# A change to a kernel

A Trainium2 kernel in raw Bass. Each change is traced through the code before it is run; then its result is given, and at the end why.

## The inputs

From the reference program:

~~~python
D_MODEL = 1024
BATCH = 1
SEQ = 256
DEPTH = 1
DEC_BATCH = 8
DEC_SEQ = 1
PAST_LEN = 1024
PAGE_SIZE = 128
H_A = 8
DH_A = 64
Q_BLOCK = 128
FORGET_BIAS = 7.0
H_B = 4
DK_B = 64
DV_B = 128
GLA_RANK = 16
GLA_TAU = 16.0
GLA_CHUNK = 64
N_EXPERTS = 32
TOP_K = 4
D_FF = 1024
SWIGLU_LIMIT = 7.0
SWIGLU_ALPHA = 1.702
MOE_BLOCK = 128
RMS_EPS = 1e-6
W_A = H_A * DH_A
WK_B = H_B * DK_B
WV_B = H_B * DV_B
IN_SIZES = (W_A, W_A, W_A, H_A, WK_B, WK_B, WV_B, WV_B, GLA_RANK, D_MODEL, D_MODEL)
D_IN = sum(IN_SIZES)
kernel_name = "fox_gla_parallel_moe_adaln_step"
_drawn_inputs = setup_inputs
def setup_inputs(seed: int = 0) -> dict:
    key = jax.random.key(seed)
    ks = jax.random.split(key, 40)
    n_pages = PAST_LEN // PAGE_SIZE
    n_phys = (DEC_BATCH * n_pages * 5) // 4
    f32 = jnp.float32
    def nrm(k, shape, scale):
        return jax.random.normal(k, shape, f32) * scale
    L = DEPTH
    d = D_MODEL
    inputs = {
        "x_prompt": nrm(ks[0], (BATCH, SEQ, d), 1.0),
        "x_sample": nrm(ks[1], (DEC_BATCH, DEC_SEQ, d), 1.0),
        "c_prompt": nrm(ks[2], (BATCH, d), 1.0),
        "c_sample": nrm(ks[3], (DEC_BATCH, d), 1.0),
        "cache_k": nrm(ks[4], (L, n_phys, PAGE_SIZE, H_A, DH_A), 1.0),
        "cache_v": nrm(ks[5], (L, n_phys, PAGE_SIZE, H_A, DH_A), 1.0),
        "cache_logf": jax.nn.log_sigmoid(FORGET_BIAS + nrm(ks[6], (L, n_phys, PAGE_SIZE, H_A), 1.0)),
        "state_gla": nrm(ks[7], (L, DEC_BATCH, H_B, DK_B, DV_B), 0.5),
        "page_table": jax.random.permutation(ks[8], n_phys)[:DEC_BATCH * n_pages]
                          .reshape(DEC_BATCH, n_pages).astype(jnp.int32),
        "g_mix": 1.0 + nrm(ks[9], (L, d), 0.01),
        "g_ffn": 1.0 + nrm(ks[10], (L, d), 0.01),
        "g_final": 1.0 + nrm(ks[11], (d,), 0.01),
        "w_ada": nrm(ks[12], (L, d, 6 * d), 0.5 * d ** -0.5),
        "b_ada": nrm(ks[13], (L, 6 * d), 0.01),
        "w_in": nrm(ks[14], (L, d, D_IN), d ** -0.5),
        "b_f": FORGET_BIAS + nrm(ks[15], (L, H_A), 0.5),
        "w_alpha": nrm(ks[16], (L, GLA_RANK, WK_B), GLA_RANK ** -0.5),
        "b_alpha": nrm(ks[17], (L, WK_B), 0.5),
        "g_gla": 1.0 + nrm(ks[18], (L, WV_B), 0.01),
        "w_branch": nrm(ks[19], (L, W_A + WV_B, d), W_A ** -0.5),
        "w_o": nrm(ks[20], (L, d, d), d ** -0.5),
        "w_router": nrm(ks[21], (L, d, N_EXPERTS), d ** -0.5),
        "b_router": nrm(ks[22], (L, N_EXPERTS), 0.01),
        "w_gu": nrm(ks[23], (L, N_EXPERTS, d, 2 * D_FF), d ** -0.5),
        "b_gu": nrm(ks[24], (L, N_EXPERTS, 2 * D_FF), 0.01),
        "w_d": nrm(ks[25], (L, N_EXPERTS, D_FF, d), D_FF ** -0.5),
        "b_d": nrm(ks[26], (L, N_EXPERTS, d), 0.01),
    }
    return inputs
def setup_inputs(seed=0):
    import zlib
    import numpy as np
    out = dict(_drawn_inputs(seed))
    spreads = {}
    factors = {'cache_k': 6.706,
     'cache_v': 5.467,
     'cache_logf': 200.0,
     'g_mix': 3.969,
     'g_ffn': 13.88,
     'g_final': 187.055,
     'g_gla': 30.05,
     'b_router': 24.821,
     'b_gu': 100.561,
     'b_d': 200.0}
    for name, (base, spread) in spreads.items():
        noise = np.random.default_rng([zlib.crc32(name.encode()), seed]).standard_normal(out[name].shape)
        drawn = base * np.exp(spread * noise) if base else spread * noise
        out[name] = __import__('jax').numpy.asarray(drawn.astype(out[name].dtype))
    for name, factor in factors.items():
        out[name] = (out[name] * factor).astype(out[name].dtype)
    return out
~~~

## The kernel

This version passes the check below. Parts that the changes do not touch are left out, as marked.

~~~python
from contextlib import ExitStack
import concourse.bass as bass
import numpy as np
from concourse import mybir
F32 = mybir.dt.float32
I32 = mybir.dt.int32
U32 = mybir.dt.uint32
ALU = mybir.AluOpType
ACT = mybir.ActivationFunctionType
AX_X = mybir.AxisListType.X
P = 128
D = 1024
# ... lines 13 to 23 left out
CAP = 64
PCAP = CAP - NS
# ... lines 26 to 29 left out
MAX_ROUNDS = -(-TP // PCAP)
# ... lines 31 to 35 left out
EXP_CLAMP = 80.0
QA, KA, VA, FA = 0, 512, 1024, 1536
QB, KB, VB = 1544, 1800, 2056
RB, ALR, GA, GB = 2568, 3080, 3096, 4120
TOK_TILES = [(0, 128), (128, 128), (256, 8)]
RING = ("ada0:0 ada1:1 qa:4 ada2:2 ada3:3 ka:5 K0:0 va:1 K1:2 fqk:3 K2:4 K3:0 vb:5 K4:2 rb:1 K5:4 K6:3 ga0:0 K7:5 "
        "ga1:2 ada4:4 ada5:1 ada6:3 V0:0 V1:5 V2:4 V3:1 state:3 gb0:0 V4:5 V5:4 V6:1 V7:2 ada7:5 gb1:4 ada8:1 ada9:2 "
        "ada10:3 ada11:5 wb0:0 wb1:1 wo0:2 wo1:3")
ITEMS = [pair.split(":")[0] for pair in RING.split()]
SLOT_OF = {pair.split(":")[0]: int(pair.split(":")[1]) for pair in RING.split()}
WIN = {"qa": (QA, 512), "ka": (KA, 512), "va": (VA, 512), "fqk": (QB, 512), "vb": (VB, 512),
       "rb": (RB, 512), "ga0": (GA, 512), "ga1": (GA + 512, 512), "gb0": (GB, 512), "gb1": (GB + 512, 512)}
SLOTS = 6
PLACES = 8
SLOT = 512 * KT
H2_BANKS = (0, 1, 7, 5)
LAST = ["gb1", "ada11", "wb0", "wb1", "wo0", "wo1"]
# ... lines 53 to 58 stand in the diff
            "b_alpha": (76, 2)}
N_VEC = 78
N_SMALL = 800
def decoder_step(nc, x_prompt, x_sample, c_prompt, c_sample, cache_k, cache_v, cache_logf, state_gla,
                 page_table, g_mix, g_ffn, g_final, w_ada, b_ada, w_in, b_f, w_alpha, b_alpha, g_gla,
                 w_branch, w_o, w_router, b_router, w_gu, b_gu, w_d, b_d,
                 y_prompt, y_sample, k_prompt, v_prompt, logf_prompt, gla_prompt,
                 k_sample, v_sample, logf_sample, gla_sample):
    with ExitStack() as ctx:
        def sb(name, shape, dt=F32):
            return ctx.enter_context(nc.sbuf_tensor(name, shape, dt))
        def sem(name):
            return ctx.enter_context(nc.semaphore(name))
        ps = ctx.enter_context(nc.psum_tensor("ps", [P, 8, 512], F32))
        ring = sb("ring", [P, SLOTS, SLOT])
        early = sb("early", [P, 2 * D + SLOT])
        zone = sb("zone", [P, 8656 + SLOT])
# ... lines 76 to 78 left out
        before = sb("before", [P, P])
        after = sb("after", [P, P])
        keep_s_le_t = sb("keep_s_le_t", [P, CH])
        slots_iota = sb("slots_iota", [P, PCAP])
# ... lines 83 to 87 left out
        modT = sb("modT", [P, 48, 9])
        gain1 = sb("gain1", [P, KT, 9])
        gain2 = sb("gain2", [P, KT, 9])
# ... lines 91 to 110 left out
        ALLP = slice(0, P)
        tok = part(early, ALLP, 0, 3, D)
# ... lines 113 to 130 left out
        past_lf = tok[:, 0, 0:512].rearrange("p (a j) -> p a j", j=PAGES)
        past_suffix = tok[:, 0, 512:1024].rearrange("p (a j) -> p a j", j=PAGES)
# ... lines 133 to 146 left out
        q_first = tok[:, :, :].rearrange("p a (b c) -> p (a b) c", c=WA)
# ... lines 148 to 152 left out
        kd_tok = tok[:, 0, 0:512].rearrange("p (i c k) -> p i c k", i=2, c=NCH)
        stack = tok[:, 1:3, :].rearrange("p a b -> p (a b)").rearrange("p (c h v) -> p c h v", c=NCH, h=HB)
# ... lines 155 to 164 left out
        xg = part(zone, ALLP, 2112, KT, 4, CAP)
# ... lines 166 to 170 left out
        b_gu_rows = part(zone, ALLP, 6208, 512)
        pick = part(zone, ALLP, 6720, 2, 4, PCAP)
        put = part(zone, ALLP, 7168, 3, 4, CAP)
        putT = part(zone, ALLP, 7936, 2, T)
        place = part(zone, ALLP, 8464, 3, NE)
        gates = part(zone, ALLP, 8560, 3, NE)
        w_r = part(attn_flat, ALLP, 0, KT, NE)
        b_d_sb = k_flat[0:NE, 0:D]
        gatesT = k_flat[0:NE, D:D + T]
        logitsT = gatesT
        sq_zone = part(zone, ALLP, 2112, 4, T)
        hidT = oT[:, :, :].rearrange("p a b -> p (a b)")[:, 0:KT * P].rearrange("p (k c) -> p k c", c=P)
        ye_tok = [v_tok[:, :, :].rearrange("p a b -> p (a b)"), gla_S[:, :, :, :].rearrange("p a b c -> p (a b c)")]
        oT_flat = oT[:, :, :].rearrange("p a b -> p (a b)")
        spare = {6: [[(gate_hid, 0, 2 * FF)], [(ye_tok[0], 0, FF), (ye_tok[1], FF, FF)]],
                 7: [[(zone, 0, 2 * FF)], [(oT_flat, 0, FF), (spare_1024, FF, FF)]]}
        def columns_in(homes, c):
# ... lines 188 to 193 stand in the diff
        def tiny(rows, *dims):
            off = at[0]
            at[0] += int(np.prod(dims))
            assert at[0] <= N_SMALL, at[0]
            return part(small, slice(0, rows), off, *dims)
        row_max = tiny(P, 16)
        row_sum = tiny(P, 16)
        ob_rms = row_sum[:, 0:12]
        row_inv = tiny(P, 16)
        b_last = tiny(P, 2 * NCH)
        la_new = tiny(P, 2, NS)
        qb_new = tiny(P, 2, NS, 2)
        s_new = tiny(P, HA, NS)
        f_diag = tiny(NS, HA, NS)
        f_new = tiny(P, HA, NS)
        dec_max = tiny(P, HA * NS)
# ... lines 210 to 254 left out
        vector_full, vector_free = sem("vector_full"), sem("vector_free")
# ... lines 256 to 262 left out
        def sig(name):
            if name not in named:
                named[name] = sem("s_" + name)
            return named[name]
        v_index, a_index, q_index = {}, {}, {}
# ... lines 268 to 310 left out
        def _(pe):
            def vector_bank(ahead=0):
                n = len(v_index) + ahead
                if n >= 3:
                    pe.wait_ge(vector_free, n - 2)
                return ps[:, 2 + n % 3, :]
            def vector_filled(ins, name):
                ins.then_inc(vector_full, 1)
                v_index[name] = len(v_index) + 1
# ... lines 320 to 327 left out
            def from_vector(name):
                pe.wait_ge(vector_free, v_index[name])
# ... lines 330 to 341 left out
            def turn_tokens(ks):
                for k in ks:
                    bank = vector_bank()
                    for t, (t0, tn) in enumerate(TOK_TILES):
                        ins = transpose(bank[:, t0:t0 + tn], tok[0:tn, t, feature_columns(k)])
# ... lines 347 to 391 left out
            def turn_modulation(n):
# ... lines 393 to 396 left out
                vector_filled(ins, f"modT{n}")
# ... lines 398 to 441 left out
            mod_flat = modT[:, :, :].rearrange("p a b -> p (a b)")
# ... lines 443 to 605 left out
            for s in range(11):
# ... lines 607 to 623 left out
                elif s in (1, 3, 4):
                    modulate(4, ps[:, 7, :], [{1: 0, 3: 1, 4: 2}[s]])
                elif s in (5, 7, 8):
# ... lines 627 to 737 left out
            def branch_tile(n, m):
# ... lines 739 to 743 left out
                if m == KT - 1:
                    freed[f"wb{n}"] = (vector_full, len(v_index))
            arrived(pe, "wb0")
            pe.wait_ge(sig("oT"), 1)
            for m in range(KT):
# ... lines 749 to 751 left out
                if m == 4:
# ... lines 753 to 755 left out
                    for k in range(KT):
                        rows = slice(NE * (k % 4), NE * (k % 4) + NE)
                        ins = pe.matmul(bank[rows, 0:9], w_r[:, k, :], modT[:, 24 + k, 0:9],
# ... lines 759 to 792 left out
            for m in range(KT):
# ... lines 794 to 799 left out
                    ins = pe.matmul(bank[:, 0:T], wo[m // 4][:, k, feature_columns(m % 4)], hT[:, k, :],
                                    start=(k == 0), stop=(k == KT - 1))
                vector_filled(ins, f"out{m}")
                if m % 4 == 3:
                    freed[f"wo{m // 4}"] = (vector_full, len(v_index))
                if m == 5:
                    raw_logits(range(4))
            raw_logits(range(4, KT - 1))
            pe.wait_ge(sig("sq_sum"), 1)
            token_squares(sq_sum, False)
            raw_logits(range(KT - 1, KT)).then_inc(routed("raw_full")[0], 1)
            pe.wait_ge(sig("x1_sq"), KT)
            token_squares(sq_zone[:, (KT - 1) % 4, :], True).then_inc(routed("x1_sums")[0], 1)
            pe.wait_ge(*routed("raw_taken"))
            for t, (t0, tn) in enumerate(TOK_TILES):
                ins = pe.matmul(ps[0:tn, 6, t * NE:(t + 1) * NE], raw_parts[:, t0:t0 + tn], row_in_32,
                                start=True, stop=True)
# ... lines 817 to 823 stand in the diff
                    ins = transpose(ps[:, H2_BANKS[n], k * P:(k + 1) * P], xT[:, 4 * g + k, t * P:(t + 1) * P])
                ins.then_inc(sig("h2_full"), 1)
            def gate_bias(par, banks):
                for c in banks:
                    for j in range(2):
                        rows = slice(NE * c, NE * c + NE)
# ... lines 830 to 850 stand in the diff
                pe.wait_ge(sig("read"), q * 10 + 3)
                for t, (t0, tn) in enumerate(TOK_TILES):
                    ins = transpose(ps[0:NE, 6, t0:t0 + tn], gates[0:tn, t, :])
                ins.then_inc(sig("bias_filled"), 1)
                pe.wait_ge(sig("bias_taken"), 1)
                for m in range(KT):
                    if m >= 2:
                        pe.wait_ge(sig("bias_taken"), m)
                    elif m == 1:
                        pe.wait_ge(sig("read"), q * 10 + 4)
                    pe.matmul(ps[:, 6 + m % 2, 0:T], b_d_sb[:, feature_columns(m)], gatesT,
                              start=True, stop=True).then_inc(sig("bias_filled"), 1)
                for g in range(2):
                    pe.wait_ge(sig("bias_taken"), KT + g)
                    for k in range(4):
                        n = VEC_ROWS["g_final"][0] + 4 * g + k
                        ins = pe.matmul(ps[:, 6 + g, feature_columns(k)], vecT[:, n:n + 1].to_broadcast([P, P]),
                                        ident[:, :], start=True, stop=True)
                    ins.then_inc(sig("bias_filled"), 1)
            def gather(q, cold):
                pe.wait_ge(sig("pick_ready"), q + 1)
                for i in range(KT // 2):
                    if i >= 2:
                        pe.wait_ge(sig("read"), q * 10 + (i - 1))
                    elif not cold:
                        pe.wait_ge(sig("read"), q * 10 + (i - 1))
                    bank = ps[:, 6 + i % 2, :]
                    for kk in range(2):
                        k = 2 * i + kk
                        for t in range(2):
                            ins = pe.matmul(bank[:, kk * 4 * PCAP:(kk + 1) * 4 * PCAP], tok[:, t, k * P:(k + 1) * P],
# ... lines 882 to 901 stand in the diff
                return places[slot]
            def gate_up(q, par, edge, cold, gone, half_by_half=False, between=None, by_tile=False, in_halves=False, units=False):
                n = q * 2 + par
                if not cold:
                    if par == 0:
                        pe.wait_ge(sig("rows_ready"), q + 1)
                    pe.wait_ge(sig("up_clipped" if half_by_half else "hid_ready"), n)
                    gate_bias(par, range(4))
                for k in range(KT):
                    order = (0, 2, 1, 3) if in_halves and k == KT - 1 else range(4)
                    in_spare = cold and edge and k >= KT - SPARES
                    if cold and edge and k == KT - SPARES:
                        pe.wait_ge(sig("spares_landed"), 16 * sum(len(h) for i in range(KT - SPARES, KT) for h in spare[i]))
                    if by_tile and not in_spare:
                        w = expert_slot("gu", k, q, par, edge, gone)[:, 0:2 * 2 * FF].rearrange("p (j c) -> p j c", j=2)
                    elif units and k == KT - 2:
                        pe.wait_ge(sig("units_landed"), 16 * sum(len(homes) for homes in unit.values()))
# ... lines 919 to 926 stand in the diff
                        for j in range(2):
                            cols = slice(c * 512, (c + 1) * 512)
                            if in_spare:
                                rows = columns_in(spare[k][j], c)
                            elif units and (j, k) in unit:
                                rows = columns_in(unit[j, k], c)
                            else:
                                rows = w[:, j, cols] if by_tile else w_two[j][:, k % 2, cols]
                            ins = pe.matmul(ps[64 * j:64 * j + CAP, c, :], xg[:, k, 2 * par + j, :], rows,
                                            start=False, stop=(k == KT - 1), skip_group_check=True)
                            if not by_tile and k % 2 == 1 and c == 3:
                                ins.then_inc(sig("spares_used" if units and (j, k) in unit else "slots_used"), 1)
                        if in_halves and k == KT - 1 and c == 2:
# ... lines 940 to 945 stand in the diff
                return slice((k // 4) * 4 * P + k % 4, (k // 4 + 1) * 4 * P, 4)
            def turn_last_hidden(rnd, q, n):
                if n < 3:
                    pe.wait_ge(sig("hid_half"), rnd * 3 + (n + 1))
                else:
                    pe.wait_ge(sig("hid_ready"), q * 2 + 2)
                if n < 2:
                    pe.wait_ge(sig("half_added"), rnd * 2 * KT + (KT + 7 + n))
                for k in range(2):
                    c0 = (n // 2) * 2 * P + k * P
                    ins = transpose(ps[:, 6 + n % 2, c0:c0 + P], hid[:, n * 2 * P + k:(n + 1) * 2 * P:2])
                ins.then_inc(sig("hid_turned" if n < 2 else "filled"), 1)
            def keep_busy(bank, n):
                for _ in range(n):
                    pe.matmul(ps[:, bank, 0:P], ones[:, :], ones[:, :], start=True, stop=True, skip_group_check=True)
            def turn_hidden(q, par, first, last_rnd=None, after_bias=False):
                pe.wait_ge(sig("hid_ready"), q * 2 + (par + 1))
                for g in range(2):
                    if last_rnd is not None:
                        pe.wait_ge(sig("half_added"), last_rnd * 2 * KT + (7 + g))
                    if par == 0 or first:
                        pe.wait_ge(sig("read"), q * 10 + (3 + 2 * par + g))
# ... lines 968 to 973 left out
                    ins.then_inc(sig("filled"), 1)
            def turn_put(q, last=False):
                pe.wait_ge(sig("put_ready"), q + 1)
                for par in range(2):
                    if last:
                        pe.wait_ge(sig("added"), q * KT + (par - 1 + KT))
                    else:
                        pe.wait_ge(sig("read"), q * 10 + (7 + par))
# ... lines 982 to 984 left out
                    ins.then_inc(sig("filled"), 1)
            def down(q, par, edge, cold, gone, rnd=0, in_rows=False):
                n = q * 2 + par
                if not cold:
                    pe.wait_ge(sig("ye_ready"), n)
                for k in range(KT):
# ... lines 991 to 993 left out
                    elif in_rows and kk % 2 == 0:
                        pe.wait_ge(sig("read"), q * 10 + (9 + kk // 2))
                    elif kk == 0:
                        pe.wait_ge(sig("read"), q * 10 + (5 + 2 * par + s))
# ... lines 998 to 1004 left out
                    elif in_rows or kk == 0:
# ... lines 1006 to 1016 left out
            def early_half(rnd, q):
                pe.wait_ge(sig("ye_ready"), (q - 1) * 2 + 1)
                for m in range(KT):
                    if m >= 2:
                        pe.wait_ge(sig("half_added"), rnd * 2 * KT + (m - 1))
                    else:
                        pe.wait_ge(sig("read"), q * 10 + (3 + m))
                    pe.matmul(ps[:, 6 + m % 2, 0:T], ye_tok[0][:, feature_columns(m)], putT[:, 0, :],
                              start=True, stop=True).then_inc(sig("half_summed"), 1)
            def half_products(rnd, q, blocks):
                for m in blocks:
                    if m >= 2:
                        pe.wait_ge(sig("half_added"), rnd * 2 * KT + (KT + m - 1))
                    else:
                        pe.wait_ge(sig("ye_ready"), q * 2 + 1)
                        pe.wait_ge(sig("read"), q * 10 + (7 + m))
                        if m == 0:
                            pe.wait_ge(sig("read"), q * 10 + 8)
# ... lines 1035 to 1055 left out
            def last_quad(rnd, q):
                def between(s):
                    if s == 0:
                        turn_put(q, True)
                    elif s == 1:
                        half_products(rnd, q, range(6))
                    elif s == 2:
# ... lines 1063 to 1079 left out
                for t in range(2):
                    final_turns(rnd, q, t)
                final_samples(rnd)
            def combine(q, pars=(0, 1)):
                pe.wait_ge(sig("ye_ready"), q * 2 + 2)
                pe.wait_ge(sig("read"), q * 10 + 10)
                for m in range(KT):
                    if m >= 2:
                        pe.wait_ge(sig("added"), q * KT + (KT + m - 1))
                    else:
                        pe.wait_ge(sig("read"), q * 10 + (15 + m))
                    for par in pars:
                        ins = pe.matmul(ps[:, 6 + m % 2, 0:T], ye_tok[par][:, feature_columns(m)], putT[:, par, :],
                                        start=(par == pars[0]), stop=(par == 1))
                    ins.then_inc(sig("summed"), 1)
            def quad(q, first, cold, gone, bias=False, units=False):
                if bias:
# ... lines 1097 to 1104 stand in the diff
                    down(q - 1, 1, False, False, gone)
                    turn_hidden(q, 0, first, after_bias=bias)
                    combine(q - 1)
                    gate_up(q, 1, False, False, gone)
                down(q, 0, False, cold, gone)
                turn_hidden(q, 1, first)
                turn_put(q)
                gather(q + 1, False)
            def one_round(rnd):
                q = rnd * QUADS
                cold = isinstance(rnd, int)
                if not cold:
                    pe.wait_ge(sig("added"), q * KT + KT)
# ... lines 1118 to 1124 stand in the diff
                quad(q, True, cold, gone)
                with pe.Fori(1, UNIT_QUAD) as i:
                    quad(q + i, False, False, gone)
                quad(q + UNIT_QUAD, False, False, GONE, units=cold)
                quad(q + BIAS_QUAD, False, False, GONE, bias=cold)
# ... lines 1130 to 1136 stand in the diff
            with pe.If(rounds > 1):
                with pe.Fori(1, rounds) as rnd:
                    one_round(rnd)
        @block.scalar
        def _(act):
            def dma(out, in_, name):
                act.dma_start(out, in_).then_inc(sig(name), 16)
            def row(vec, n, width=P):
                return vec[0].rearrange("(r p) -> r p", p=width)[0:n, :]
            dma(c_rows[0:1, :], c_prompt, "c_rows")
            dma(c_rows[1:9, :], c_sample, "c_rows")
            vectors = {"b_ada": b_ada, "g_mix": g_mix, "g_ffn": g_ffn, "g_gla": g_gla, "b_alpha": b_alpha}
            for name, (r0, n) in VEC_ROWS.items():
                if r0 >= 72:
                    dma(plain_rows[r0 - 72:r0 - 72 + n, :], row(vectors[name], n), "vec_rows")
                    continue
                src = row(vectors[name], n // 2, 2 * P) if name != "g_final" else g_final.rearrange("(r p) -> r p", p=2 * P)
# ... lines 1154 to 1161 left out
            def copy_out(dst, name, rows=P, cols=T, func=ACT.Copy, scale=1.0):
# ... lines 1163 to 1166 left out
                nc.scalar.activation(dst, src, func, scale=scale).then_inc(scalar_free, 1)
            def log1p_exp(x, ready, done):
# ... lines 1169 to 1171 left out
                nc.scalar.activation(x, x, ACT.Ln, bias=1.0).then_inc(sig(done), 1)
# ... lines 1173 to 1176 left out
            for t, (t0, tn) in enumerate(TOK_TILES):
                if t:
                    act.wait_ge(sig("ssq"), t)
                nc.scalar.activation(junk[0:tn, :], tok[0:tn, t, :], ACT.Square,
# ... lines 1181 to 1183 left out
            def take_rows(n, bank_no):
                act.wait_ge(sig(f"mod{n}_full"), 1)
                if n:
                    act.wait_ge(vector_full, v_index["o_past1" if n == 1 else "modT1"])
# ... lines 1188 to 1194 left out
            for k in range(1, KT, 2):
                nc.scalar.activation(hT[:, k, 0:TP], hT[:, k, 0:TP], ACT.Copy,
                                     scale=gain1[:, k, 0:1]).then_inc(sig("h_odd"), 1)
            for i in range(3):
                copy_out(qT[:, i, :], f"q{i}", scale=SCALE)
            take_half_rows(1)
            copy_out(qT[:, 3, :], "q3", scale=SCALE)
            act.wait_ge(vector_free, v_index["shift1"])
            for k in range(1, KT, 2):
                nc.scalar.activation(hT[:, k, 0:TP], hT[:, k, 0:TP], ACT.Identity, bias=modT[:, k, 0:1])\
                    .then_inc(sig("h_odd"), 1)
            copy_out(mod_rows, "q_shift_rows", cols=WA, scale=SCALE)
# ... lines 1207 to 1222 left out
            copy_out(qbT[:, 0, :], "qb0", scale=DK ** -0.5)
            token_rows("k", 0)
            copy_out(qbT[:, 1, :], "qb1", scale=DK ** -0.5)
# ... lines 1226 to 1237 left out
            nc.scalar.activation(e_k.rearrange("p a b -> p (a b)"), d, ACT.Exp, scale=-1.0)\
# ... lines 1239 to 1246 left out
            def head_exp(h):
                act.wait_ge(sig("neg_max"), h + 1)
                sc = attn[:, h % 2, :]
                nc.scalar.activation(sc[:, 0:P], sc[:, 0:P], ACT.Exp, bias=row_max[:, 2 * h:2 * h + 1],
                                     accum_out=row_sum[:, 2 * h:2 * h + 1])
                nc.scalar.activation(sc[:, P:3 * P], sc[:, P:3 * P], ACT.Exp,
                                     bias=row_max[:, 2 * h + 1:2 * h + 2],
                                     accum_out=row_sum[:, 2 * h + 1:2 * h + 2]).then_inc(sig("exps"), 1)
            def head_turned(h):
                if h >= 2 and h % 2 == 0:
                    act.wait_ge(sig("pv_even"), h // 2)
                if h >= 2 and h % 2 == 1:
                    act.wait_ge(vector_full, v_index[f"o{h // 2 - 1}"])
# ... lines 1260 to 1300 left out
            act.wait_ge(vector_free, v_index["ob1"])
            nc.scalar.activation(ob_sq[:, 0:8, :], ob_tok, ACT.Square).then_inc(sig("ob_squares_root"), 1)
            take_gates(1)
            act.wait_ge(sig("new_rows_taken"), 1)
            nc.scalar.activation(ob_sq[:, 8:12, :], new_rows, ACT.Square).then_inc(sig("ob_squares_root"), 1)
            act.wait_ge(sig("ob_var_scaled"), 1)
            nc.scalar.activation(ob_rms, ob_rms, ACT.Sqrt).then_inc(sig("ob_squares_root"), 1)
            take_gates(1)
            take_rows(1, 7)
            take_gates(4)
            take_rows(2, 7)
            def squares(x_ready, sq_ready):
                for k in range(KT):
                    act.wait_ge(sig(x_ready), k + 1)
                    nc.scalar.activation(sq_zone[:, k % 4, :], xT[:, k, :], ACT.Square).then_inc(sig(sq_ready), 1)
            squares("x1", "x1_sq")
            act.wait_ge(*routed("x1_var"))
# ... lines 1318 to 1324 stand in the diff
            act.wait_ge(*routed("top_shift"))
            nc.scalar.activation(logits, logits, ACT.Exp).then_inc(sig("top_exp"), 1)
            def take_gathered(q):
                for i in range(KT // 2):
                    act.wait_ge(sig("filled"), q * 10 + (i + 1))
                    for kk in range(2):
                        k = 2 * i + kk
                        ins = nc.scalar.activation(
                            xg[:, k, :, 0:PCAP],
# ... lines 1334 to 1349 stand in the diff
                nc.scalar.activation(out, gate, ACT.Sigmoid, scale=ALPHA).then_inc(sig("sig_ready"), 1)
            def take_last_hidden(rnd, q, n):
                if n < 2:
                    act.wait_ge(sig("hid_turned"), rnd * 2 + (n + 1))
                else:
                    act.wait_ge(sig("filled"), q * 10 + (7 + n))
                c0 = (n // 2) * 2 * P
                nc.scalar.activation(hidT[:, 2 * n:2 * n + 2, :].rearrange("p a b -> p (a b)"),
                                     ps[:, 6 + n % 2, c0:c0 + 2 * P], ACT.Copy).then_inc(sig("hid_taken" if n < 2 else "read"), 1)
            def last_sigmoid(rnd, q, n):
                cols = slice(n * 2 * P, (n + 1) * 2 * P)
                if n < 3:
                    act.wait_ge(sig("gate_half"), rnd * 3 + (n + 1))
                else:
                    act.wait_ge(sig("gate_ready"), q * 2 + 2)
                nc.scalar.activation(sig_ps[:, cols], hid[:, cols], ACT.Sigmoid, scale=ALPHA)\
                    .then_inc(sig("sig_half" if n < 3 else "sig_ready"), 1)
            def take_hidden(q, par):
                for g in range(2):
                    act.wait_ge(sig("filled"), q * 10 + (5 + 2 * par + g))
                    nc.scalar.activation(hidT[:, 4 * g:4 * g + 4, :].rearrange("p a b -> p (a b)"), ps[:, 6 + g, :],
                                         ACT.Copy).then_inc(sig("read"), 1)
            def take_put(q, last=False):
                for par in range(2):
                    act.wait_ge(sig("filled"), q * 10 + ((7 if last else 9) + par))
                    nc.scalar.activation(putT[:, par, :], ps[:, 6 + par, 0:T], ACT.Copy).then_inc(sig("read"), 1)
# ... lines 1376 to 1380 left out
            def finish(rnd, q):
# ... lines 1382 to 1386 left out
                for t in range(2):
# ... lines 1388 to 1391 left out
                    nc.scalar.activation(x2_inv[:, t:t + 1], x2_ss[:, t:t + 1], ACT.Sqrt,
                                         bias=eps_col[:, 0:1], scale=1.0 / D).then_inc(sig("x2_roots"), 1)
                act.wait_ge(sig("x2_turned"), rnd * 3 + 3)
                nc.scalar.activation(x2_inv[0:NS, 2:3], ps[0:NS, 6, 0:1], ACT.Sqrt,
                                     bias=eps_col[0:NS, 0:1], scale=1.0 / D).then_inc(sig("x2_roots"), 1)
                act.wait_ge(sig("x2_samples"), rnd * 3 + 3)
                nc.scalar.activation(tok[0:NS, 2, :], ps[0:NS, 4:6, :].rearrange("p a b -> p (a b)"), ACT.Copy,
                                     scale=x2_inv[0:NS, 2:3]).then_inc(sig("y_samples"), 1)
# ... lines 1400 to 1406 left out
                take_last_hidden(rnd, q, 0)
                last_sigmoid(rnd, q, 1)
                last_sigmoid(rnd, q, 2)
                take_last_hidden(rnd, q, 1)
                last_sigmoid(rnd, q, 3)
                take_last_hidden(rnd, q, 2)
                take_last_hidden(rnd, q, 3)
            def quad(q, first, gone, cold=False):
                sigmoid(q, 0, apart=cold)
                if not first:
                    take_output(q - 1, 1, gone)
                take_hidden(q, 0)
                sigmoid(q, 1)
                take_output(q, 0, gone)
                take_hidden(q, 1)
                take_put(q)
                take_gathered(q + 1)
# ... lines 1424 to 1431 stand in the diff
                quad(q, True, gone, cold=isinstance(rnd, int))
                with act.Fori(1, UNIT_QUAD) as i:
                    quad(q + i, False, gone)
                with act.Fori(UNIT_QUAD, QUADS - 1) as i:
                    quad(q + i, False, GONE)
                last_quad(rnd, q + (QUADS - 1))
                finish(rnd, q + (QUADS - 1))
            act.wait_ge(sig("gla_stored"), 32)
            act.wait_ge(sig("stored_early"), 16 * 6)
            one_round(0)
            act.wait_ge(sig("rounds"), 1)
            rounds = act.value_load(rounds_i[0:1, 0:1], min_val=1, max_val=MAX_ROUNDS)
            with act.If(rounds > 1):
                with act.Fori(1, rounds) as rnd:
                    one_round(rnd)
        @block.vector
        def _(dve):
# ... lines 1449 to 1453 left out
            def take(name):
                dve.wait_ge(vector_full, v_index[name])
                return ps[:, 2 + (v_index[name] - 1) % 3, :]
            def give(ins, name, then_read=False):
                ins.then_inc(vector_free, 1)
                if then_read:
                    dve.wait_ge(vector_free, v_index[name])
# ... lines 1461 to 1470 left out
            def take_tokens(ks):
                for k in ks:
# ... lines 1473 to 1489 left out
            def modulation_half(half, name):
                first = KT * (1 - half)
                b = vec["b_ada"][:, first:first + KT].rearrange("p (q j) -> p q j", j=2)
                give(V.tensor_tensor(modT[:, first:first + KT, :].rearrange("p (q j) c -> p q j c", j=2),
# ... lines 1494 to 1496 left out
            def modulation(n):
                bank = take(f"modT{n}")
                b = vec["b_ada"][:, 16 * n:16 * n + 16].rearrange("p (q j) -> p q j", j=4)
                give(V.tensor_tensor(modT[:, 16 * n:16 * n + 16, :].rearrange("p (q j) c -> p q j c", j=4),
                                     bank.rearrange("p (j q c) -> p q j c", j=4, q=4)[:, :, :, 0:9],
                                     b.unsqueeze(3).to_broadcast([P, 4, 4, 9]), ALU.add),
                     f"modT{n}", then_read=True)
# ... lines 1504 to 1507 left out
            V.scalar_tensor_tensor(out=gain1[:, :, :], in0=modT[:, KT:2 * KT, :], scalar=1.0,
# ... lines 1509 to 1516 left out
            chain(V.tensor_tensor(hT[:, :, TP:T], hT[:, :, TP:T], modT[:, 0:KT, 1:9], ALU.add))
            for k in range(0, KT, 2):
                V.tensor_scalar(hT[:, k, 0:TP], hT[:, k, 0:TP], modT[:, k, 0:1], None, ALU.add)\
# ... lines 1520 to 1764 left out
            dve.wait_ge(vector_free, v_index["kv11"])
# ... lines 1766 to 1814 left out
            for m in range(KT):
                give(V.tensor_tensor(hT[:, m, :], take(f"y0_{m}")[:, 0:T], gaT[m], ALU.mult), f"y0_{m}")
                if m == 0:
                    modulation(2)
                    chain(V.scalar_tensor_tensor(out=gain2[:, :, :], in0=modT[:, 32:32 + KT, :], scalar=1.0,
                                                 in1=across(vec["g_ffn"], 9), op0=ALU.add, op1=ALU.mult))
                    dve.wait_ge(sig("w_r"), 32)
                    V.tensor_tensor(wr_gain, w_r, gain2[:, :, 0:1].to_broadcast([P, KT, NE]), ALU.mult)\
# ... lines 1823 to 1841 left out
            def set_rows(q):
                V.tensor_copy(expert_row, row_in_32[:, bass.ds(q * 4, 4)].unsqueeze(2).to_broadcast([P, 4, CAP]))\
                    .then_inc(sig("rows_ready"), 1)
            set_rows(0)
            for m in range(KT):
# ... lines 1847 to 1855 left out
                V.tensor_tensor(tmp, branch[:, TP:T], modT[:, gate, 1:9], ALU.mult)
                give(V.scalar_tensor_tensor(out=xT[:, m, 0:TP], in0=branch[:, 0:TP], scalar=modT[:, gate, 0:1],
# ... lines 1858 to 1861 left out
                V.tensor_tensor(xs_gain[:, m, :], xT[:, m, TP:T], gain2[:, m, 1:9], ALU.mult)\
# ... lines 1863 to 1890 left out
            chain(V.tensor_tensor(xs_gain, xs_gain, modT[:, 24:24 + KT, 1:9], ALU.add))
            V.tensor_copy(xg[:, :, :, PCAP:CAP], xs_gain.unsqueeze(2).to_broadcast([P, KT, 4, NS]))
# ... lines 1893 to 1899 left out
            def set_pick(q):
                for t in range(2):
                    ins = V.tensor_tensor(pick[:, t, :, :], slots_iota[:, :].unsqueeze(1).to_broadcast([P, 4, PCAP]),
                                          place[:, t, bass.ds(q * 4, 4)].unsqueeze(2).to_broadcast([P, 4, PCAP]),
                                          ALU.is_equal)
                ins.then_inc(sig("pick_ready"), 1)
            def set_put(q, qq):
                dve.wait_ge(sig("filled"), q * 10 + 4)
                dve.wait_ge(sig("pick_ready"), q + 1)
                for t in range(2):
                    V.tensor_tensor(put[:, t, :, 0:PCAP], pick[:, t, :, :],
                                    gates[:, t, bass.ds(qq * 4, 4)].unsqueeze(2).to_broadcast([P, 4, PCAP]), ALU.mult)
                V.tensor_tensor(put[0:NS, 2, :, PCAP:CAP], ident[0:NS, 0:NS].unsqueeze(1).to_broadcast([NS, 4, NS]),
# ... lines 1913 to 1925 left out
            def swiglu(q, par, first, gone, after_turn=None, units=False):
# ... lines 1927 to 1930 left out
                if after_turn is not None:
                    dve.wait_ge(sig("filled"), after_turn)
# ... lines 1933 to 1940 left out
            def add_tile(m):
                bank = ps[:, 6 + m % 2, :]
                V.tensor_tensor(sample_acc[:, m, :], sample_acc[:, m, :], bank[:, TP:T], ALU.add)
                return V.scalar_tensor_tensor(out=xT[:, m, 0:TP], in0=bank[:, 0:TP], scalar=modT[:, 40 + m, 0:1],
# ... lines 1945 to 1949 left out
            def last_swiglu(rnd, q):
                n = q * 2 + 1
                for part_no in range(4):
# ... lines 1953 to 1957 left out
                    elif part_no == 2:
# ... lines 1959 to 1978 left out
            def last_quad(rnd, q, qq):
# ... lines 1980 to 1991 left out
                chain(V.tensor_tensor(sample_acc, sample_acc, modT[:, 40:40 + KT, 1:9], ALU.mult))
                chain(V.tensor_tensor(xT[:, :, TP:T], xT[:, :, TP:T], sample_acc, ALU.add))
                last_swiglu(rnd, q)
            def quad(q, qq, first, cold, gone, units=False):
                if cold:
# ... lines 1997 to 1999 left out
                if cold:
# ... lines 2001 to 2007 left out
                if cold:
# ... lines 2009 to 2012 left out
            def one_round(rnd):
                q = rnd * QUADS
                cold = isinstance(rnd, int)
                if not cold:
                    chain(V.memset(sample_acc, 0.0))
                    V.memset(gates[0:NS, 2, :], 0.0)
                    V.tensor_scalar(place[:, 0:2, :], place[:, 0:2, :], float(-PCAP), None, ALU.add)\
# ... lines 2020 to 2022 left out
                if cold:
# ... lines 2024 to 2026 left out
                gone = SPARES if cold else GONE
                quad(q, 0, True, cold, gone)
                with dve.Fori(1, UNIT_QUAD) as i:
                    quad(q + i, i, False, False, gone)
                quad(q + UNIT_QUAD, UNIT_QUAD, False, False, GONE, units=cold)
                if cold:
# ... lines 2033 to 2038 left out
            def finish(rnd, q):
                def samples(g):
                    ms = slice(4 * g, 4 * g + 4)
                    return V.tensor_tensor(qk_new[:, ms, :], ps[:, ms, TP:T], modT[:, 40 + 4 * g:44 + 4 * g, 1:9], ALU.mult)
                for m in range(KT):
                    dve.wait_ge(sig("summed"), q * KT + (m + 1))
                    V.scalar_tensor_tensor(out=xT[:, m, 0:TP], in0=ps[:, m, 0:TP], scalar=modT[:, 40 + m, 0:1],
# ... lines 2046 to 2064 left out
            def rounds_and_gates():
# ... lines 2066 to 2068 left out
                for r in range(1, MAX_ROUNDS):
                    ins = V.tensor_scalar(thresholds[:, r - 1:r], rounds_f[:, 0:1], float(PCAP * r), None, ALU.is_gt)
# ... lines 2071 to 2097 left out
        def _(sp):
# ... lines 2099 to 2104 left out
            def load(item):
# ... lines 2106 to 2125 left out
                elif item == "qa":
# ... lines 2127 to 2130 left out
                elif item in WIN:
# ... lines 2132 to 2135 left out
                elif item[0] in "KV":
# ... lines 2137 to 2141 left out
                elif item == "state":
# ... lines 2143 to 2145 left out
                elif item[1] == "b":
# ... lines 2147 to 2157 left out
            sp.dma_start(tok[:, 0:2, :], x_prompt[0].rearrange("(t p) d -> p t d", p=P)).then_inc(sig("x_tok"), 16)
            sp.dma_start(tok[0:NS, 2, :], x_sample.rearrange("b s d -> (b s) d")).then_inc(sig("x_tok"), 16)
            for item in ITEMS:
# ... lines 2161 to 2166 left out
                if item == "ga0":
                    sp.wait_ge(vector_free, v_index["f_tok"])
# ... lines 2169 to 2186 left out
            def load_expert(kind, q, qq, par, edge, gone, phase_one=False, by_tile=False, units=False):
                for i in range(8 if kind == "gu" else 4):
# ... lines 2189 to 2191 left out
                    if phase_one and edge:
                        if i == 2:
                            sp.wait_ge(vector_free, v_index["ob_new"])
# ... lines 2195 to 2219 left out
                    elif kind == "gu":
# ... lines 2221 to 2279 left out
            sp.dma_start(y_sample.rearrange("b s d -> (b s) d"), tok[0:NS, 2, :]).then_inc(sig("stored"), 16)
# ... lines 2281 to 2283 left out
        def _(pool):
# ... lines 2285 to 2301 left out
            nc.gpsimd.iota(slots_iota[:, :], pattern=[[1, PCAP]], base=1, channel_multiplier=0,
# ... lines 2303 to 2311 left out
            pool.wait_ge(vector_free, v_index["q_rows"])
# ... lines 2313 to 2319 left out
            pool.wait_ge(vector_free, v_index["vb_rows"])
# ... lines 2321 to 2337 left out
            pool.wait_ge(vector_free, v_index["kv11"])
# ... lines 2339 to 2341 left out
            pool.wait_ge(vector_free, v_index["ob1"])
# ... lines 2343 to 2346 left out
            for c in range(4):
                nc.gpsimd.dma_start(b_gu_rows[NE * c:NE * c + NE, :], b_gu[0, :, c * 512:(c + 1) * 512])\
                    .then_inc(sig("b_gu_rows"), 16)
# ... lines 2350 to 2372 left out
~~~

## The check

Each version is built for the chip and then run in the instruction-level simulator with its race detector on. The run must end, and the outputs must be finite and agree with the reference within bounds. A version can fail by a data race, a semaphore race, a deadlock, NaN or inf, wrong values, a read of memory that it has not written, or a refusal by the build. The simulator fills memory that was never written with NaN and refuses most reads of bytes that still belong to an earlier tile. The race detector takes semaphore waits and drains, with what follows from them, as order. Queue order serves between TensorE's matmuls and transposes, except in the row-tile case below; on another engine it does not order a compute instruction's write after an earlier compute instruction's read, whatever the distance. It also counts as data races, when nothing orders them, two engines on one PSUM bank and 32-partition quadrant, reads included; two matmuls from different row tiles of one tiling mode into one bank and quadrant; and two Pool instructions in which different Q7 cores both read or both write the same 16 partitions, the cores being counted from each operand's start partition. A wait on an engine's compute instruction covers its earlier compute instructions. Most reads of SBUF or PSUM bytes last written under another tensor's name are refused, padding included.

## Change 1, to the kernel above

~~~diff
--- before.py
+++ after.py
@@ -53,6 +53,7 @@
 EXPERT_SLOTS = [SLOT_OF[item] for item in LAST[0:4]] + [7] + [SLOT_OF[item] for item in LAST[4:6]] + [6]
 SPARES = 2
 GONE = SPARES + 2
+FIRST_PARTS = [(0, (0, 1)), (0, (2, 3)), (0, (4, 5, 6, 7)), (1, range(8))]
 ROUTE_PE = ("raw_full", "x1_sums", "raw_summed", "places", "counts")
 ROUTE_DVE = ("raw_taken", "x1_var", "x1_inv", "chosen", "top_shift")
 VEC_ROWS = {"b_ada": (0, 48), "g_mix": (48, 8), "g_ffn": (56, 8), "g_final": (64, 8), "g_gla": (72, 4),
@@ -188,6 +189,8 @@
             for home, c0, width in homes:
                 if c0 <= c * 512 < c0 + width:
                     return home[:, c * 512 - c0:(c + 1) * 512 - c0]
+        def first_columns(k):
+            return ps[:, 6 + k // 4, (k % 4) * 2 * PCAP:(k % 4 + 1) * 2 * PCAP]
         expert_row = dec_scores[:, :, :].rearrange("p a b -> p (a b)")[:, 0:4 * CAP].rearrange("p (e c) -> p e c", c=CAP)
         sample_acc = dec_scores[:, :, :].rearrange("p a b -> p (a b)")[:, 4 * CAP:4 * CAP + KT * NS].rearrange("p (k c) -> p k c", c=NS)
         at = [0]
@@ -817,7 +820,7 @@
             ins.then_inc(routed("raw_summed")[0], 1)
             pe.wait_ge(scalar_free, len(a_index))
             for n in range(4):
-                t, g = n // 2, n % 2
+                t, g = n % 2, n // 2
                 if n == 2:
                     pe.wait_ge(*routed("x1_var"))
                 for k in range(4):
@@ -830,21 +833,19 @@
                         pe.matmul(ps[64 * j:64 * j + CAP, c, :], expert_row[rows, 2 * par + j, :],
                                   b_gu_rows[rows, :], start=True, stop=False,
                                   skip_group_check=True)
-            pe.wait_ge(sig("rows_ready"), 1)
-            pe.wait_ge(sig("b_gu_rows"), 64)
-            pe.wait_ge(vector_free, len(v_index))
-            gate_bias(0, (2, 3))
             pe.wait_ge(*routed("chosen"))
             bank = ps[:, 6, 256:512]
             pe.matmul(bank[:, 0:NE], before[:, :], chosen[:, 0, :], start=True, stop=True)
             pe.matmul(bank[:, NE:2 * NE], ones[:, :], chosen[:, 0, :], start=True, stop=False)
             pe.matmul(bank[:, NE:2 * NE], before[:, :], chosen[:, 1, :], start=False, stop=True)\
                 .then_inc(routed("places")[0], 1)
+            pe.wait_ge(sig("rows_ready"), 1)
+            pe.wait_ge(sig("b_gu_rows"), 64)
+            pe.wait_ge(vector_free, len(v_index))
             pe.matmul(ps[:, 4, 0:NE], ones[:, :], chosen[:, 0, :], start=True, stop=False)
             pe.matmul(ps[:, 4, 0:NE], ones[:, :], chosen[:, 1, :], start=False, stop=True)\
                 .then_inc(routed("counts")[0], 1)
-            pe.wait_ge(sig("h2_tok"), 2)
-            gate_bias(0, (0, 1))
+            gate_bias(0, (2, 3))
             def output_bias(q):
                 pe.wait_ge(sig("b_d"), 16)
                 pe.wait_ge(sig("gates"), 1)
@@ -882,20 +883,21 @@
                                             pick[:, t, :, :].rearrange("p e s -> p (e s)"),
                                             start=(t == 0), stop=(t == 1))
                     ins.then_inc(sig("filled"), 1)
-            def gather_half(par):
-                if par == 0:
+            def gather_part(n):
+                par, ks = FIRST_PARTS[n]
+                if n == 0:
                     pe.wait_ge(sig("pick_ready"), 1)
-                for i in range(2):
-                    if par:
-                        pe.wait_ge(sig("read"), 1 + i)
-                    bank = ps[:, 6 + i, :]
-                    for kk in range(4):
-                        k = 4 * i + kk
-                        for t in range(2):
-                            ins = pe.matmul(bank[:, kk * 2 * PCAP:(kk + 1) * 2 * PCAP], tok[:, t, k * P:(k + 1) * P],
-                                            pick[:, t, 2 * par:2 * par + 2, :].rearrange("p e s -> p (e s)"),
-                                            start=(t == 0), stop=(t == 1))
-                    ins.then_inc(sig("filled"), 1)
+                    pe.wait_ge(sig("h2_tok"), 2)
+                elif n == 1:
+                    pe.wait_ge(sig("h2_tok"), 4)
+                elif n == 3:
+                    pe.wait_ge(sig("read"), 3)
+                for k in ks:
+                    for t in range(2):
+                        ins = pe.matmul(first_columns(k), tok[:, t, k * P:(k + 1) * P],
+                                        pick[:, t, 2 * par:2 * par + 2, :].rearrange("p e s -> p (e s)"),
+                                        start=(t == 0), stop=(t == 1))
+                ins.then_inc(sig("filled"), 1)
             def expert_slot(kind, i, q, par, edge, gone):
                 _, slot, value = expert_load(kind, i, q, par, edge, gone)
                 pe.wait_ge(landed[slot], value)
@@ -919,8 +921,10 @@
                     elif k % 2 == 0 and not in_spare:
                         w_two = [expert_slot("gu", k + j, q, par, edge, gone)[:, 0:2 * 2 * FF].rearrange("p (k c) -> p k c", k=2)
                                  for j in range(2)]
-                    if k % 2 == 0 and (cold or (par == 1 and half_by_half)):
-                        pe.wait_ge(sig("read"), 1 + k // 4 + 2 * par)
+                    if cold and k in (0, 2, 4):
+                        pe.wait_ge(sig("read"), 1 + k // 2)
+                    elif k == 0 and par == 1 and half_by_half:
+                        pe.wait_ge(sig("read"), 4)
                     elif k % 2 == 0 and par == 0:
                         pe.wait_ge(sig("read"), q * 10 + (k // 2 + 1))
                     for c in order:
@@ -940,6 +944,8 @@
                             ins.then_inc(sig("half_full"), 1)
                     if by_tile:
                         ins.then_inc(sig("spares_used" if in_spare else "slots_used"), 1)
+                    if cold and k in (0, 1, 6):
+                        gather_part({0: 1, 1: 2, 6: 3}[k])
                     if between is not None and k % 2 == 1:
                         between(k // 2)
             def hidden_columns(k):
@@ -1097,8 +1103,6 @@
                     output_bias(q)
                 gate_up(q, 0, first, cold, SPARES if units else gone, by_tile=first, units=units)
                 if first:
-                    if cold:
-                        gather_half(1)
                     gate_up(q, 1, False, False, gone, cold, by_tile=True)
                     turn_hidden(q, 0, first)
                 else:
@@ -1118,7 +1122,8 @@
                     pe.wait_ge(sig("y_ready"), rnd * 2)
                     pe.wait_ge(sig("y_samples"), rnd)
                 if cold:
-                    gather_half(0)
+                    gather_part(0)
+                    gate_bias(0, (0, 1))
                 else:
                     gather(q, True)
                 gone = SPARES if cold else GONE
@@ -1130,7 +1135,6 @@
                 with pe.Fori(BIAS_QUAD + 1, QUADS - 1) as i:
                     quad(q + i, False, False, GONE)
                 last_quad(rnd, q + (QUADS - 1))
-            pe.wait_ge(sig("h2_tok"), 4)
             one_round(0)
             pe.wait_ge(sig("rounds"), 1)
             rounds = pe.value_load(rounds_i[0:1, 0:1], min_val=1, max_val=MAX_ROUNDS)
@@ -1318,7 +1322,7 @@
             nc.scalar.activation(x1_inv, x1_inv, ACT.Sqrt).then_inc(sig("x1_rms"), 1)
             act.wait_ge(*routed("x1_inv"))
             for n in range(4):
-                t, g = n // 2, n % 2
+                t, g = n % 2, n // 2
                 act.wait_ge(sig("h2_full"), n + 1)
                 nc.scalar.activation(tok[:, t, g * 512:(g + 1) * 512], ps[:, H2_BANKS[n], :], ACT.Copy,
                                      scale=x1_inv[:, t:t + 1]).then_inc(sig("h2_tok"), 1)
@@ -1334,16 +1338,14 @@
                             ps[:, 6 + i % 2, kk * 4 * PCAP:(kk + 1) * 4 * PCAP].rearrange("p (e s) -> p e s", s=PCAP),
                             ACT.Identity, bias=modT[:, 24 + k, 0:1], scale=gain2[:, k, 0:1])
                     ins.then_inc(sig("read"), 1)
-            def take_half(par):
-                for i in range(2):
-                    act.wait_ge(sig("filled"), 2 * par + i + 1)
-                    for kk in range(4):
-                        k = 4 * i + kk
-                        ins = nc.scalar.activation(
-                            xg[:, k, 2 * par:2 * par + 2, 0:PCAP],
-                            ps[:, 6 + i, kk * 2 * PCAP:(kk + 1) * 2 * PCAP].rearrange("p (e s) -> p e s", s=PCAP),
-                            ACT.Identity, bias=modT[:, 24 + k, 0:1], scale=gain2[:, k, 0:1])
-                    ins.then_inc(sig("read"), 1)
+            def take_part(n):
+                par, ks = FIRST_PARTS[n]
+                act.wait_ge(sig("filled"), n + 1)
+                for k in ks:
+                    ins = nc.scalar.activation(xg[:, k, 2 * par:2 * par + 2, 0:PCAP],
+                                               first_columns(k).rearrange("p (e s) -> p e s", s=PCAP),
+                                               ACT.Identity, bias=modT[:, 24 + k, 0:1], scale=gain2[:, k, 0:1])
+                ins.then_inc(sig("read"), 1)
             def sigmoid(q, par, apart=False):
                 act.wait_ge(sig("gate_ready"), q * 2 + (par + 1))
                 out, gate = (first_sig[:, :], first_gate) if apart else (sig_ps, hid)
@@ -1424,8 +1426,8 @@
             def one_round(rnd):
                 q = rnd * QUADS
                 if isinstance(rnd, int):
-                    take_half(0)
-                    take_half(1)
+                    for n in range(4):
+                        take_part(n)
                 else:
                     take_gathered(q)
                 gone = SPARES if isinstance(rnd, int) else GONE
~~~

### Trace

**Step 1. The diff, hunk by hunk.**
- `FIRST_PARTS`: four parts of the first gather, given as (par, ks): (0, k 0-1), (0, k 2-3), (0, k 4-7), (1, k 0-7).
- `first_columns(k)`: PSUM bank 6 for k 0-3 and bank 7 for k 4-7, 2*PCAP columns each.
- PE h2 loop: `t, g = n % 2, n // 2`; banks 0, 1, 7, 5 by n stay.
- PE routing block: the waits on `rows_ready`, `b_gu_rows` and `vector_free` move behind the `places` matmuls. `gate_bias(0, (2, 3))` goes last. The `h2_tok` 2 wait and `gate_bias(0, (0, 1))` leave.
- `gather_half` becomes `gather_part`, with waits on `pick_ready`, `h2_tok`, `read` and one `filled` each.
- `gate_up`: new conditions for the `read` waits, and `gather_part` calls after k 0, 1 and 6 when cold.
- `quad`: `gather_half(1)` leaves.
- `one_round` on PE: `gather_part(0)`, then `gate_bias(0, (0, 1))`; the `h2_tok` 4 wait before it is removed.
- ACT: the same t/g swap; `take_part` replaces `take_half`, with one `filled` wait and one `read` increment each.

**Step 2. The swapped h2 order.** PE and ACT both use `t, g = n % 2, n // 2`. n=0 gives t 0, g 0; n=1 gives t 1, g 0; n=2 gives t 0, g 1; n=3 gives t 1, g 1. After `h2_tok` 2, both token tiles hold columns 0:512, which is k 0-3. `gather_part(0)` reads `tok[:, t, k * P:(k + 1) * P]` for t 0 and 1, k 0 and 1, after `pe.wait_ge(sig("h2_tok"), 2)`. That data is there. Bank 7 is still first written at n=2, behind the `x1_var` wait. No mismatch between the two engines.

**Step 3. The moved waits in the routing block.** Does anything now touch a vector bank too early? `vector_bank` uses banks 2, 3 and 4. The `places` matmuls write bank 6 columns 256:512, behind the `chosen` wait as before. The `counts` matmuls write bank 4, and `pe.wait_ge(vector_free, len(v_index))` stands just ahead of them. `gate_bias(0, (2, 3))` writes banks 2 and 3 later still. It reads `expert_row` and `b_gu_rows`, whose waits precede it. The moved wait does its work.

**Step 4. Banks 0 and 1.** ACT reads these in h2 copies n=0 and n=1. `gate_bias(0, (0, 1))` now follows `gather_part(0)`, whose `h2_tok` 2 wait sits on the same PE queue. Those reads are complete by then. Bank 5 (n=3) is not written before `gather_part(1)` has waited for `h2_tok` 4; gate_up at k=0 writes banks 0 to 3 only.

**Step 5. Bank 6 shared by parts 0 and 1.** PCAP is 64 - 8 = 56, so each k takes 112 columns and four take 448, inside 512. Part 0 fills columns 0:224 and part 1 fills 224:448. The PSUM page makes PE writing while ACT reads one bank and quadrant a collision even at disjoint columns. Is ACT done with part 0 when part 1 is written? In `gate_up`, `if cold and k in (0, 2, 4): pe.wait_ge(sig("read"), 1 + k // 2)` gives `read` 1 at k=0, and `gather_part(1)` is issued after k=0. ACT raises `read` only after its last copy of the part. Part 0 has been read, so there is no collision. `start=True` for each k clears bits, not data, as the Trainium skill says under PSUM, and no accumulation group is left half done in the bank.

The DVE read of `places` from bank 6 precedes `pick_ready` by dependence, since `set_pick` uses `place`; the deciding instructions are left out.

**Step 6. Part 2 and its bank 7.** It has no wait of its own. `gather_part(1)` waited for `h2_tok` 4, which covers both the ACT read of bank 7 (n=2) and the `tok` columns for k 4-7. ACT may be reading bank 6 for part 1 meanwhile, which is another bank. Nothing overlaps.

**Step 7. Samples in `xg`.** gate_up at k=0 reads `xg[:, 0, 0:2, :]`, including columns PCAP:CAP. DVE writes those with `V.tensor_copy(xg[:, :, :, PCAP:CAP], ...)` ahead of `set_pick`, and PE has waited for `pick_ready` 1. A wait on an engine's compute instruction covers its earlier compute instructions. ACT's writes for par 1 go to experts 2:4, apart from the 0:2 that PE is reading.

**Step 8. The `read` waits of the cold gate_up, traced.** The call is `gate_up(q, 0, first, cold, ...)` with q=0, par=0 and cold True. The chain is:
- `if cold and k in (0, 2, 4)`: wait `read` >= 1 + k//2
- `elif k == 0 and par == 1 and half_by_half`: wait `read` >= 4
- `elif k % 2 == 0 and par == 0`: wait `read` >= q * 10 + (k // 2 + 1)

By hand:
- k=0: `read` >= 1, from part 0. Matmuls, then `gather_part(1)`, `filled` 2.
- k=1: no branch. xg k=1 is in part 0. Then `gather_part(2)`, `filled` 3.
- k=2: `read` >= 2, part 1, covering k 2-3.
- k=3: none.
- k=4: `read` >= 3, part 2, covering k 4-7.
- k=5: none.
- k=6: is this free of waits? 6 is not in (0, 2, 4), so the first branch is false. par is 0, so the second is false. `k % 2 == 0 and par == 0` is true, and nothing in it excludes cold. PE waits for `read` >= 0 + (3 + 1) = 4.

In the old chain the first branch, `k % 2 == 0 and (cold or ...)`, caught k=6 with value 1 + 6//4 = 2, so the last branch was never reached when cold.

**Step 9. Can `read` reach 4 there?** At that point ACT has done `take_part(0)`, `(1)` and `(2)`, giving `read` 3. The fourth increment comes from `take_part(3)`, after `act.wait_ge(sig("filled"), n + 1)`, that is `filled` >= 4. `filled` stands at 3. Its fourth increment ends `gather_part(3)`, called by `if cold and k in (0, 1, 6)` after the k=6 matmuls, behind the very wait on the same PE queue.

Could another instruction raise `read` to 4? The ten per quad are four gathered, two plus two in `take_hidden` and two in `take_put`, all on ACT. The others follow `take_part(3)` in ACT's program and need later `filled` counts. No printed line elsewhere raises either semaphore. DVE's `set_put` also waits for `filled` 4, so it offers no way out.

Does k=6 reach the chain, being a spare? The weight chain that tests `in_spare` is a separate `if`; the `read` chain has no `in_spare` test. It is reached.

**Step 10. The rest.** gate_up par 1 waits `read` >= 4 at k=0, which suits part 3 covering all k. Part 3 rewrites banks 6 and 7 behind `read` 3, so every earlier part has been consumed. Rounds other than the first have cold False and keep their values 1 to 4. The operands are legal: ACT reads PSUM and writes SBUF.

**Step 11. Weighing.** The bank sharing, token order and moved waits hold up. The k=6 trip of the cold `gate_up` falls through to the general branch and waits for a fourth `read` that depends on PE's own later `gather_part(3)`. This is independent of timing and happens in the always-executed first round. The forecast is that PE and ACT stop against each other for ever, with no race or wrong value met before it in the printed lines.

Verdict before the run: it deadlocks (chance of passing: 3 in 100).

### Result

The version deadlocked.

~~~text
DeadlockException: Deadlock detected!
simulate(): machine quiescent with 52 timeline(s) still parked — deadlock:
  core 0 I-10496: parked on SemWait { wait: SyncWait { sync_type: semaphore, id: 179, ant_name: Some("s_spares_used"), wait_mode: sem_ge_imm, wait_value: Some(2), wait_reg: None }, receive_overhead_ns: 0 }
  core 0 I-12798: parked on SemWait { wait: SyncWait { sync_type: semaphore, id: 179, ant_name: Some("s_spares_used"), wait_mode: sem_ge_imm, wait_value: Some(4), wait_reg: None }, receive_overhead_ns: 8 }
  core 0 I-1456: parked on SemWait { wait: SyncWait { sync_type: semaphore, id: 176, ant_name: Some("s_read"), wait_mode: sem_ge_imm, wait_value: Some(4), wait_reg: None }, receive_overhead_ns: 29 }
[cut]
~~~

## Trying a fix

Steps 8 and 9 found this fault. The third line of the message parks on `s_read` with wait value 4, the wait traced for k=6. The two `s_spares_used` lines, values 2 and 4, likely belong to later loads; the rest is cut. The general branch must exclude `cold`.

~~~diff
--- before.py
+++ after.py
@@ -926,5 +926,5 @@
                     elif k == 0 and par == 1 and half_by_half:
                         pe.wait_ge(sig("read"), 4)
-                    elif k % 2 == 0 and par == 0:
+                    elif not cold and k % 2 == 0 and par == 0:
                         pe.wait_ge(sig("read"), q * 10 + (k // 2 + 1))
                     for c in order:
~~~

At k=6 of the cold trip PE now goes on under `read` 3, which already covers `xg` for k 4-7. `gather_part(3)` then raises `filled` to 4, and ACT raises `read` to 4 for the par 1 trip. Warm trips keep their waits. What remains is a fault that the stop hid, in left-out lines that use banks 6 and 7 or the earlier `filled` counts. Ten `read` increments per quad still add up, so a pass is likely. Chance of passing: 88 in 100.

The patched version passed the check.

The pass confirms that the k=6 wait stopped the kernel and shows no second fault behind it; the patched version was not run on a chip. The patch cures the fault and gives up neither order nor overlap. "The general branch must exclude `cold`" is too strong: `gather_part(3)` could instead be issued after k=5, ahead of the k=6 wait, at the cost of its place behind the k=6 matmuls.

## Why change 1 failed

An engine runs its queue in program order, so a wait can never be met by a count that needs a later instruction of that queue. This follows from the code. Before the change, `gather_half(1)` came after the whole cold trip, whose `read` waits asked only for the two counts that follow `gather_half(0)`. A chip would hang too (not run): the Trainium skill's page on debugging hangs names unsatisfiable semaphore waits as a cause.

The trace in hindsight. The forecast was right, and by the true cause. Steps 8 and 9 decided it.

Step 9 has one false sentence: "No printed line elsewhere raises either semaphore." `turn_hidden`, `turn_put`, `turn_last_hidden` and `gather` also raise `filled`; they come later on PE's own queue, so they cannot help. `take_last_hidden` also raises `read`, but later in ACT's program than `take_part(3)`.

Step 3 gives the columns of the `places` matmuls too widely: `bank` is the view 256:512 of bank 6, and the matmuls write its first 2*NE columns, 256:320. Nothing in the forecast hangs on it.

Step 7 rested on left-out lines for where `set_pick` is first called, and step 5 for the DVE read of bank 6, as it said. The patched version's pass settles those doubts for the checker.

To carry over. When an engine's work is split so that any part of it is issued inside a loop that waits on a shared counter, evaluate the full if/elif chain for every trip, and check that no trip waits for a count that needs a part issued later on the same queue.
